# A change to a kernel

A Trainium2 kernel in raw Bass. Each change is traced through the code before it is run; then its result is given, and at the end why.

## The inputs

From the reference program:

~~~python
D_MODEL = 1024
BATCH = 1
SEQ = 256
DEPTH = 1
GRID_W = 64
CTX_LEN = 256
HEAD_DIM = 64
A_HEADS = 8
A_KV_HEADS = 2
A_GROUP = A_HEADS // A_KV_HEADS
A_WIDTH = A_HEADS * HEAD_DIM
B_HEADS = 4
B_V_DIM = 2 * HEAD_DIM
B_WIDTH = B_HEADS * B_V_DIM
N_BRANCH = 2
A_Q_COLS = A_HEADS * HEAD_DIM
A_KV_COLS = A_KV_HEADS * HEAD_DIM
B_QK_COLS = B_HEADS * 2 * HEAD_DIM
IN_SPLIT = [A_Q_COLS, A_KV_COLS, A_KV_COLS, B_QK_COLS, B_QK_COLS, B_WIDTH, D_MODEL, D_MODEL]
IN_COLS = sum(IN_SPLIT)
IN_OFFSETS = [int(v) for v in np.cumsum(IN_SPLIT)[:-1]]
ROPE_THETA = 10000.0
AXIS_PAIRS = HEAD_DIM // 4
Q_BLOCK = 128
N_EXPERTS = 32
TOP_K = 4
D_EXPERT = D_MODEL
SWIGLU_LIMIT = 7.0
SWIGLU_ALPHA = 1.702
MOE_BLOCK = 128
N_MOD = 6
EPS = 1e-6
SUBLN_EPS = 1e-5
N_HEADS_SB = 8
N_HEADS_FOX = 8
N_HEADS_MOBA = 8
BRANCH_WIDTH = 8 * HEAD_DIM
N_BRANCH_2 = 3
D_FF = 4 * D_MODEL
MOBA_BLOCK = 256
MOBA_TOPK = 3
MOBA_Q_CHUNK = 32
RMS_EPS = 1e-6
NEG_INF = -1e30
FORGET_BIAS_INIT = 2.0
def setup_inputs(seed=0):
    out = dict(first_inputs(seed))
    for name, value in second_inputs(seed + 1).items():
        if name != "x":
            out[name + "_2"] = value
    return out
def setup_inputs(seed=0):
    import zlib
    import numpy as np
    out = dict(_drawn_inputs(seed))
    spreads = {}
    factors = {'norm_attn': 4.557,
     'q_norm_a': 8.0,
     'k_norm_a': 8.0,
     'q_norm_b': 6.902,
     'k_norm_b': 7.443,
     'lambda_q1': 4.374,
     'lambda_q2': 181.104,
     'lambda_k2': 4.676,
     'subln_b': 3.871,
     'router_b': 3.994,
     'b_gate': 8.0,
     'b_up': 8.0,
     'b_down': 8.0,
     'norm_mix_2': 4.473,
     'norm_mlp_2': 9.299,
     'norm_final_2': 19.997}
    for name, (base, spread) in spreads.items():
        noise = np.random.default_rng([zlib.crc32(name.encode()), seed]).standard_normal(out[name].shape)
        drawn = base * np.exp(spread * noise) if base else spread * noise
        out[name] = __import__('jax').numpy.asarray(drawn.astype(out[name].dtype))
    for name, factor in factors.items():
        out[name] = (out[name] * factor).astype(out[name].dtype)
    return out
~~~

## The kernel

This version passes the check below. Parts that the changes do not touch are left out, as marked.

~~~python
import math
from contextlib import ExitStack
import numpy as np
import concourse.bass as bass
from concourse import mybir
F32 = mybir.dt.float32
I32 = mybir.dt.int32
ALU = mybir.AluOpType
ACT = mybir.ActivationFunctionType
AX = mybir.AxisListType
P = 128
T = 256
TT = T // P
CTX = 256
D = 1024
KC = D // P
HD = 64
# ... lines 18 to 20 left out
N_EXP, TOP_K = 32, 4
# ... lines 22 to 27 left out
RING = 6
RING2 = 4
CAP = 64
EG = 4
GROUPS = N_EXP // EG
BLK_EXP = 6
# ... lines 34 to 36 left out
W_GATE, W_OA, W_OB, W_OUT, W_MOE = 17, 21, 22, 23, 25
W_QKV2 = W_MOE + N_EXP * BLK_EXP
# ... lines 39 to 41 left out
W_UP2 = W_OUT2 + 2
W_DOWN2 = W_UP2 + 8
W_END = W_DOWN2 + 8
C_ID, C_SUF, C_STRICT, C_ULE, C_ONES, C_ADDT, C_ZERO, C_CMASK, C_NREL = (
# ... lines 46 to 69 left out
    both = np.repeat(cos, 2, axis=1)
# ... lines 71 to 77 left out
def two_blocks(nc, t, out):
    ctx = ExitStack()
    with ctx:
# ... lines 81 to 83 left out
        def sem(name):
            if name not in sems:
                sems[name] = ctx.enter_context(nc.semaphore(name))
            return sems[name]
# ... lines 88 to 93 left out
        g_moe = sb("g_moe", D)
# ... lines 95 to 100 left out
        ps_t = ctx.enter_context(nc.psum_tensor("ps", [P, 8 * 512], F32))
        def area(at, words):
            assert at + words <= ARENA
            return arena[:, at:at + words]
        def bank(b, n=512):
            return ps_t[:, 512 * b:512 * b + n]
# ... lines 107 to 114 left out
        ident = cst(C_ID)
# ... lines 116 to 202 left out
        hT2 = area(0, 2048).rearrange("p (j q) -> p j q", j=KC)
        Q2 = area(2048, 3072).rearrange("p (b c q) -> p b c q", b=3, c=4)
        K2 = area(8192, 3072).rearrange("p (b c k) -> p b c k", b=3, c=4)
        V2 = area(11264, 3072).rearrange("p (b t c) -> p b t c", b=3, t=TT)
        OT = area(14336, 3072).rearrange("p (b c q) -> p b c q", b=3, c=4)
# ... lines 208 to 210 left out
        P2 = area(18176, 768).rearrange("p (b w) -> p b w", b=2)
        PT2 = area(18944, 1536).rearrange("p (b w) -> p b w", b=4)
# ... lines 213 to 219 stand in the diff
        hid = area(6656, 8192).rearrange("p (j q) -> p j q", j=32)
        upc = [area(a, 1024).rearrange("p (t n) -> p t n", t=TT) for a in (19968, 14848)]
        upu, upv = area(20992, 256), area(21248, 256)
        up_a = [spare(n // 2)[:, 3072 + 512 * (n % 2):3584 + 512 * (n % 2)].rearrange("p (j q) -> p j q", j=4)
# ... lines 224 to 229 stand in the diff
            table, rest, last = {}, 0, {}
            for i in range(8):
                for n in UP_ORDER[i]:
# ... lines 233 to 235 left out
                    last[b] = 7 * i + UP_READ[i].index(n) + 1
            return table, last
        UP_BANK, UP_LAST = up_banks()
# ... lines 239 to 244 left out
        P_BANK = (None, 4, 5, 7, 6, 0, 1, 2)
        P_ORDER = (1, 2, 5, 6, 7, 4, 3)
        P_LAST = (1, 6, 5, 7, 2, 3, 4)
        def kind2(s):
            return ((2, 0, 1) if s < 6 else (0, 1, 2))[(s // 2) % 3]
# ... lines 250 to 256 stand in the diff
        loaded = [sem(f"block_loaded{s}") for s in range(RING)]
# ... lines 258 to 260 left out
        X["used"], X["before"] = block_used, W_MOE
        MRING = 8
# ... lines 263 to 274 left out
        def moe_loaded(k):
            s = MRING - 1 if k == ASIDE else moe_place(k) % MRING
            r = moe_ring(s)
            return sem(f"extra_loaded{s - 4}") if r is None else loaded[r]
# ... lines 279 to 283 left out
        loaded2 = [sem(f"block2_loaded{s}") for s in range(RING2)]
        used2 = sem("block2_used")
        block = ctx.enter_context(nc.Block())
        GROUP_BLOCKS = EG * BLK_EXP
        def weight_block(q, m, last=False):
# ... lines 289 to 293 left out
        def used_count(X, u, q, m, last=False):
            return u * GROUP_BLOCKS + (X["before"] + weight_block(q, m, last) + 2)
        def wq_view(i, cols=512):
            return slot(i)[:, 0:KC * cols].rearrange("p (j n) -> p j n", j=KC)
# ... lines 298 to 304 left out
        def ov_passes(e, n, body, before=None):
# ... lines 306 to 315 left out
        def _(sp_):
            passes = [None]
            def load(i, dst, src):
                j = i - W_QKV2
                if j >= RING2:
                    sp_.wait_ge(used2, j - RING2 + 1)
# ... lines 322 to 325 left out
                sp_.dma_start(dst, src).then_inc(loaded2[j % RING2] if j >= 0 else loaded[i % RING], 16)
# ... lines 327 to 350 left out
            def block_load(X, g, q, m, half, k):
                src = t[("w_gate", "w_up", "w_down")[m]][bass.ds(g * EG + q, 1), half * 512:half * 512 + 512, :]
                sp_.dma_start(moe_block(k).rearrange("p c n -> p (c n)"),
                              src.rearrange("e (p c) n -> p (e c n)", c=4)).then_inc(moe_loaded(k), 16)
            def expert_load(X, u, g, q, m, last=False):
                k = weight_block(q, m, last)
                for half in range(2):
                    sp_.wait_ge(X["used"], u * GROUP_BLOCKS + (X["before"] - MRING + k + half + 1))
# ... lines 359 to 364 left out
            def first_loads(X, u, first):
                for k in (0, 1, 2):
                    free = W_MOE - RING + k + 1 if first else u * GROUP_BLOCKS + (X["before"] - MRING + k + 2)
                    sp_.wait_ge(X["used"], free)
                    block_load(X, 0, 0, k // 2, k % 2, k)
                for k, (q, m) in ((4, (1, 0)), (6, (1, 1)), (8, (0, 2)), (10, (2, 0))):
                    for half in range(2):
# ... lines 372 to 374 left out
                        if n == 4 and first:
                            sp_.wait_ge(X["used"], W_MOE - RING + 4)
                        elif n in (7, 8) and first:
                            sp_.wait_ge(X["used"], W_MOE - RING + n - 2)
                        elif n > 8 and first:
                            sp_.wait_ge(X["used"], X["before"] - MRING + n)
                        elif not first:
                            sp_.wait_ge(X["used"], u * GROUP_BLOCKS + (X["before"] - MRING + n + 1))
# ... lines 383 to 436 left out
        def _(act):
# ... lines 438 to 444 left out
            act.activation(sigc, vec[:, V_C:V_C + 16], ACT.Sigmoid).then_inc(sem("sigc_done"), 1)
            def turned(i):
                act.wait_ge(sem("ht_tr"), 2 * i + 1)
                act.activation(hT[:, 0:4, P * i:P * i + P], bank(4 + 2 * (i % 2)).rearrange("p (j q) -> p j q", j=4),
                               ACT.Copy).then_inc(sem("ht_act"), 1)
            for i in range(4):
                act.wait_ge(sem(f"x_in{i}"), 16)
                src = xres[:, i, :] if i < 2 else ctx_in[:, i - 2, :]
# ... lines 453 to 495 left out
            for s in range(16):
# ... lines 497 to 509 left out
                else:
                    act.activation(VB[:, s - 12, :], b, ACT.Copy).then_inc(sem("proj_read"), 1)
# ... lines 512 to 524 left out
            def pt_out(k):
                act.wait_ge(sem("pt_done"), k + 1)
                b = bank(4 + k % 2)
                if k < 16:
# ... lines 529 to 531 left out
                    dst = pta(2 * (c % 2) + g)[:, :, P * qt:P * qt + P]
                    b = b.rearrange("p (k q) -> p k q", k=4)
                else:
                    act.wait_ge(sem("pv_done"), max(3, k - 16 + 1))
                    dst = ptb((k - 16) % 4)
                    b = b.rearrange("p (a b q) -> p a b q", a=2, b=2)
                act.activation(dst, b, ACT.Copy).then_inc(sem("pt_read"), 1)
            def pv_out(v):
                act.wait_ge(sem("pv_done"), v + 1)
                if v < 4:
                    act.activation(yaT[:, v, :], bank(6, T), ACT.Copy).then_inc(sem("pv_read"), 1)
                else:
                    act.activation(obuf[:, v - 4, :], bank(6, P), ACT.Copy).then_inc(sem("pv_read"), 1)
# ... lines 545 to 548 left out
            for k in range(24 + 1):
# ... lines 550 to 555 left out
                if gate_fill(k) is not None and gate_fill(k) % 2 == 1:
                    s = gate_fill(k) // 2
                    act.wait_ge(sem("gate_done"), s + 1)
                    act.activation(sig[:, s, :], bank(7), ACT.Copy).then_inc(sem("gate_read"), 1)
# ... lines 560 to 570 left out
            for s in range(8):
                act.activation(sig[:, s, :], sig[:, s, :], ACT.Sigmoid).then_inc(sem("sig_ready"), 1)
            for half in range(2):
                act.wait_ge(sem("ybt_done"), half + 1)
# ... lines 575 to 580 left out
            def norm_sum(dst, i, done, per):
                act.wait_ge(sem(done), per * (i + 1))
                act.activation(dst[:, i, :], xres[:, i, :], ACT.Square, accum_out=ss[:, i:i + 1]).then_inc(sem("ss_done"), 1)
# ... lines 584 to 613 left out
            def sigmoid_out(X, it, q):
                act.wait_ge(X["gate_min"], it * EG + (q + 1))
                act.activation(sbuf_, gbuf, ACT.Sigmoid, scale=ALPHA).then_inc(X["sig_done"], 1)
            def act_out(X, it, q):
                act.wait_ge(X["tr_done"], it * 5 + (q + 1 if q < 2 else q + 2))
                act.activation(actT, bank(3).rearrange("p (c f s) -> p c f s", c=4, f=2),
                               ACT.Copy).then_inc(X["tr_read"], 1)
            def group_act(X, it, u, last):
# ... lines 622 to 626 left out
                act.activation(WST, bank(3), ACT.Copy).then_inc(X["tr_read"], 1)
# ... lines 628 to 634 left out
            def pass_act(X, it0, u0, first):
                gather_out(X, it0)
                if first:
                    act.wait_ge(sem("bd_done"), 1)
                    act.activation(wtT[0:N_EXP, :], bank(3)[0:N_EXP, 0:T], ACT.Copy).then_inc(sem("bd_read"), 1)
# ... lines 640 to 650 left out
            def norm_out(i, tag, vcol):
                act.wait_ge(sem(tag + "_tr"), 2 * i + 1)
                for j in range(4):
                    last = act.activation(hT2[:, j, P * i:P * i + P], bank(4 + 2 * i)[:, P * j:P * j + P], ACT.Copy,
# ... lines 655 to 659 left out
                norm_out(i, "hx", V_NX2)
            def projected2(s):
# ... lines 662 to 675 stand in the diff
                    last = act.activation(K2[:, br, 2 * half:2 * half + 2, :],
                                          b.rearrange("p (c q) -> p c q", c=2), ACT.Copy)
                else:
                    last = act.activation(V2[:, br, half, :], b, ACT.Copy)
                last.then_inc(sem("proj2_read"), 1)
            for s in range(STICK_STEPS):
                projected2(s)
# ... lines 683 to 687 left out
            def stick_out(p):
                act.wait_ge(sem("pv2_done"), p + 1)
                act.activation(OT[:, 0, p, :], bank(6 + p % 2, T), ACT.Copy).then_inc(sem("ot_read"), 1)
            for p in range(4):
                act.wait_ge(sem("z_done"), p + 1)
# ... lines 693 to 696 left out
                act.activation(zs[:, 512:768].rearrange("p (h q) -> p h q", h=2), z[:, :, T:T + P],
                               ACT.Copy).then_inc(sem("z_read"), 1)
# ... lines 699 to 707 left out
                if p:
                    act.wait_ge(sem("pv2_done"), p)
# ... lines 710 to 712 left out
            def exps2(u):
                act.wait_ge(sem("mx2_done"), u + 1)
                for qt in range(2):
                    c0, n = (0, P) if qt == 0 else (P, T)
                    last = act.activation(P2[:, u % 2, c0:c0 + n], P2[:, u % 2, c0:c0 + n], ACT.Exp,
                                          bias=nmax[:, 2 * (u % 4) + qt:2 * (u % 4) + qt + 1],
                                          accum_out=lsum[:, 2 * (u % 4) + qt:2 * (u % 4) + qt + 1])
                last.then_inc(sem("ex2_done"), 1)
            def pt2_out(u):
                act.wait_ge(sem("pt2_done"), u + 1)
# ... lines 723 to 754 stand in the diff
                norm_sum(xn3, i, "x4_done", 2)
        @block.vector
        def _(dve):
            roots = [0]
            def mean_square(dst, sums, n, eps):
                dve.tensor_scalar(dst, sums, 1.0 / n, eps, ALU.mult, ALU.add).then_inc(sem("mean_ready"), 1)
# ... lines 761 to 777 left out
            for i in range(4):
# ... lines 779 to 782 left out
                src = xres[:, i, :] if i < 2 else ctx_in[:, i - 2, :]
                dve.tensor_scalar(xn4[:, i, :], src, rstd[:, i:i + 1], None, ALU.mult).then_inc(sem("xn_done"), 1)
# ... lines 785 to 819 left out
            for u in range(12):
# ... lines 821 to 831 left out
                src = raw[:, u % 2, 0:n].rearrange("p (h d) -> p h d", d=HD)
# ... lines 833 to 883 left out
            def normalise(k):
# ... lines 885 to 890 left out
                else:
# ... lines 892 to 898 left out
                    dve.scalar_tensor_tensor(prob[:, n % 4, :], prob[:, n % 4, :], linv[:, n:n + 1],
                                             prob[:, (n + 1) % 4, :], ALU.mult, ALU.subtract).then_inc(sem("pn_done"), 1)
# ... lines 901 to 926 left out
            def norm_tile(dst, i, sums, name):
                dve.wait_ge(sem("ss_done"), sums + i + 1)
                inverse_rms(rstd[:, i:i + 1], ss[:, i:i + 1], D, EPS)
                dve.drain()
                dve.tensor_scalar(dst[:, i, :], xres[:, i, :], rstd[:, i:i + 1], None, ALU.mult).then_inc(sem(name), 1)
# ... lines 932 to 1020 left out
            def gate_dve(X, u, q):
                dve.wait_ge(X["used"], used_count(X, u, q, 0))
# ... lines 1023 to 1026 left out
            def up_dve(X, it, u, q):
                dve.wait_ge(X["sig_done"], it * EG + (q + 1))
                dve.tensor_tensor(tbuf, gbuf, sbuf_, ALU.mult)
                dve.wait_ge(X["used"], used_count(X, u, q, 1))
# ... lines 1031 to 1039 left out
            def y_out(X, u, q, last=False):
                dve.wait_ge(X["used"], used_count(X, u, q, 2, last))
# ... lines 1042 to 1134 left out
            dve.scalar_tensor_tensor(fsm[:, 64:80], fsm[:, 0:16], 0.0, fsm[:, 48:64], ALU.min, ALU.subtract)
# ... lines 1136 to 1140 left out
            strict = cst(C_STRICT).unsqueeze(1).broadcast_to([P, 2, P])
            addt = cst(C_ADDT).unsqueeze(1).broadcast_to([P, 2, P])
# ... lines 1143 to 1148 stand in the diff
                    dve.wait_ge(sem("w_done"), p)
                dve.scalar_tensor_tensor(te, zs, -1.0, zs, ALU.mult, ALU.min).then_inc(sem("t_done"), 1)
# ... lines 1151 to 1159 left out
                dve.tensor_tensor(te, zs, ps_t[:, 2048:2048 + 768], ALU.subtract).then_inc(sem("s_read"), 1)
                dve.drain()
# ... lines 1162 to 1167 stand in the diff
                if u < 8:
                    dve.wait_ge(sem("cb_done"), u + 1)
# ... lines 1170 to 1180 left out
                dve.wait_ge(sem("sc2_done"), u + 1)
# ... lines 1182 to 1191 left out
                dve.tensor_scalar(nmax[:, m0:m0 + 2], linv[:, 16 + m0:18 + m0], -1.0, None,
                                  ALU.mult).then_inc(sem("mx2_done"), 1)
            def normalise2(u):
                m0 = 2 * (u % 4)
                dve.wait_ge(sem("ex2_done"), u + 1)
                dve.reciprocal(linv[:, m0:m0 + 2], lsum[:, m0:m0 + 2])
                dve.drain()
                for qt in range(2):
                    c0, n = (0, P) if qt == 0 else (P, T)
# ... lines 1201 to 1211 stand in the diff
                    dve.wait_ge(sem("g2_read"), 4 * n + s + 1)
                    dve.wait_ge(sem("l2_done"), 4 * n + s + 1)
                    if n == 0:
                        dve.tensor_tensor(m, bank(4 + s), sig2(n, s), ALU.mult).then_inc(sem("l2_read"), 1)
                    else:
                        dve.tensor_tensor(mt2, bank(4 + s), sig2(n, s), ALU.mult).then_inc(sem("l2_read"), 1)
                        dve.drain()
                        dve.tensor_tensor(m, m, mt2, ALU.add)
# ... lines 1220 to 1258 stand in the diff
                           hid[:, 4 * i:4 * i + 2, P:T], hid[:, 4 * i + 2:4 * i + 4, P:T],
                           [quarter_sums(i)[0][:, n] for n in range(4)]).then_inc(sem("tokens_ready"), 1)
            for step in up_sums(0):
                pass
            def x3_add(tt, hh):
                dve.wait_ge(sem("wo2_done"), 2 * tt + hh + 1)
                xx = xres[:, tt, 512 * hh:512 * hh + 512]
                dve.tensor_tensor(xx, bank(2 * tt + hh), xx, ALU.add).then_inc(sem("x3_done"), 1)
# ... lines 1267 to 1271 left out
            x3_add(1, 1)
# ... lines 1273 to 1290 stand in the diff
                elif n == 5:
                    last = dve.tensor_tensor(upv, p, upu, ALU.add)
                elif n == 7:
                    dve.tensor_tensor(c22, p, upv, ALU.add)
                    last = dve.tensor_tensor(upu, p, upu, ALU.add)
                elif n == 3:
# ... lines 1297 to 1299 left out
                last.then_inc(sem("up2_read"), 1)
# ... lines 1301 to 1306 left out
            for i in range(8):
                sums = up_sums(i + 1) if i < 7 else down_sums(0)
# ... lines 1309 to 1314 left out
            for i in range(1, 8):
                if i >= 2:
                    dve.wait_ge(used2, W_DOWN2 - W_QKV2 + i - 1)
# ... lines 1318 to 1346 left out
            dve.tensor_tensor(x21, x21, p4, ALU.subtract).then_inc(sem("x4_done"), 2)
# ... lines 1348 to 1355 left out
        def _(pe):
            def ready(i):
                j = i - W_QKV2
                if j >= 0:
                    pe.wait_ge(loaded2[j % RING2], 16 * (j // RING2 + 1))
                else:
                    pe.wait_ge(loaded[i % RING], 16 * (i // RING + 1))
            owed = [False]
            used_now = [block_used]
            def used():
                owed[0] = True
            def tell_used(first):
                if owed[0]:
                    first.then_inc(used_now[0], 1)
                owed[0] = False
# ... lines 1371 to 1399 left out
            def mod_transpose(n):
# ... lines 1401 to 1403 left out
                src = (modp2 if n else modp)[:, n % 2, :]
# ... lines 1405 to 1450 left out
            for s in range(16):
# ... lines 1452 to 1455 left out
                dst = bank(s % 4)
# ... lines 1457 to 1651 left out
            def halves(X, u, q, m, dst, stationary, last=False, between=None):
                for half in range(2):
# ... lines 1654 to 1663 left out
                    mm.then_inc(X["used"], 1)
# ... lines 1665 to 1779 left out
            def by_feature(dst, w, c0, src, chunks):
                for c in range(2):
                    last = product(dst[:, T * c:T * c + T],
                                   [(w[:, j, c0 + P * c:c0 + P * c + P], src[:, j, :]) for j in range(chunks)])
                return last
# ... lines 1785 to 1793 stand in the diff
                    pe.wait_ge(sem("hx_dve"), s + 1)
# ... lines 1795 to 1801 stand in the diff
                if half:
                    used()
                last.then_inc(sem("proj2_done"), 1)
            for s in range(STICK_STEPS):
                project2(s)
# ... lines 1807 to 1823 left out
            def stick_scores(p):
# ... lines 1825 to 1829 left out
                last.then_inc(sem("z_done"), 1)
            pe.wait_ge(sem("proj2_read"), STICK_STEPS)
            stick_scores(0)
            suffix = cst(C_SUF)
            for p in range(4):
# ... lines 1835 to 1848 left out
                if p >= 2:
                    pe.wait_ge(sem("ot_read"), p - 1)
# ... lines 1851 to 1858 left out
                last.then_inc(sem("pv2_done"), 1)
            def scores2(u):
                br, c = 1 + u // 8, u % 8 // 2
                if u < 8:
# ... lines 1863 to 1871 left out
                    last.then_inc(sem("cb_done"), 2)
                if u:
                    pe.wait_ge(sem("mx2_done"), u)
                if c == 0:
                    pe.wait_ge(sem("proj2_read"), 6 * br + 4)
                for r, c0, c1, key, q in head_pair(Q2[:, br, c, :], K2[:, br, c, :]):
# ... lines 1878 to 1880 left out
                        last = pe.matmul(bank(2 + r)[:, P:P + T], q[:, P:T], key, start=True, stop=True)
# ... lines 1882 to 1905 stand in the diff
                for d0, s0 in ((0, 0), (P, P), (2 * P, 2 * P)):
                    last = pe.transpose(bank(4)[:, d0:d0 + P], P2[:, u % 2, s0:s0 + P], ident)
# ... lines 1908 to 1916 stand in the diff
                ready(W_BR2 + n)
# ... lines 1918 to 1923 stand in the diff
                    last.then_inc(sem("l2_done"), 1)
            pe.wait_ge(sem("g2_read"), 12)
# ... lines 1926 to 1931 left out
            def up_product(i, n):
                j0, tile, source = {1: (0, 0, None), 2: (4, 0, None), 3: (4, 1, up_a[3]), 4: (4, 1, None),
                                    5: (0, 1, up_a[0]), 6: (0, 0, up_a[1]), 7: (0, 0, up_a[2])}[n]
                w, (t2, t3, t4) = wq_view(W_UP2 + i), up_b(i)
                b = {1: w[:, 0:4, 0:T], 2: w[:, 4:8, 0:T], 3: w[:, 4:8, T:2 * T], 4: t4, 5: w[:, 0:4, T:2 * T],
                     6: t2, 7: t3}[n]
# ... lines 1938 to 1944 stand in the diff
                if i >= 2:
                    pe.wait_ge(sem("hid_done"), 2 * (i - 1))
                for half in range(2):
                    for c in range(2):
                        for tt in range(TT):
                            f = 2 * half + c
                            last = pe.transpose(bank(4 + 2 * (i % 2) + half)[:, T * c + P * tt:T * c + P * tt + P],
                                                upc[i % 2][:, tt, P * f:P * f + P], ident)
                    last.then_inc(sem("up2_turned"), 1)
            for i in range(8):
                ready(W_UP2 + i)
                for m, n in enumerate(UP_ORDER[i]):
                    if i == 0:
# ... lines 1958 to 1960 left out
                        if n == 4:
                            norm_transpose(xn3, 1, "hy")
                            pe.wait_ge(sem("hy_act"), 2)
# ... lines 1964 to 1972 stand in the diff
                used()
            for i in range(8):
                ready(W_DOWN2 + i)
                pe.wait_ge(sem("hid_done"), 2 * i + 2)
                w = w4_view(W_DOWN2 + i)
                sa, (t2, t3, t4) = quarter_sums(i)
                def hidden(c, tt):
                    return hid[:, 4 * i + c, P * tt:P * tt + P]
                terms = {
# ... lines 1982 to 1984 left out
                    4: lambda c: (hidden(2 + c, 1), t4[:, c]),
                    5: lambda c: (sa[:, 0, c], w[:, c, 512:1024]),
                    6: lambda c: (sa[:, 1, c], t2[:, c]),
                    7: lambda c: (sa[:, 2, c], t3[:, c]),
# ... lines 1989 to 1998 stand in the diff
                        a, b = terms[n](c)
                        last = pe.matmul(bank(P_BANK[n]), a, b, start=i == 0 and c == 0, stop=i == 7 and c == 1)
                        tell_used(last)
# ... lines 2002 to 2040 left out
~~~

## The check

Each version is built for the chip and then run in the instruction-level simulator with its race detector on. The run must end, and the outputs must be finite and agree with the reference within bounds. A version can fail by a data race, a semaphore race, a deadlock, NaN or inf, wrong values, a read of memory that it has not written, or a refusal by the build. The simulator fills memory that was never written with NaN and refuses most reads of bytes that still belong to an earlier tile. The race detector takes semaphore waits and drains, with what follows from them, as order. Queue order serves between TensorE's matmuls and transposes, except in the row-tile case below; on another engine it does not order a compute instruction's write after an earlier compute instruction's read, whatever the distance. It also counts as data races, when nothing orders them, two engines on one PSUM bank and 32-partition quadrant, reads included; two matmuls from different row tiles of one tiling mode into one bank and quadrant; and two Pool instructions in which different Q7 cores both read or both write the same 16 partitions, the cores being counted from each operand's start partition. A wait on an engine's compute instruction covers its earlier compute instructions. Most reads of SBUF or PSUM bytes last written under another tensor's name are refused, padding included.

## Change 1, to the kernel above

~~~diff
--- before.py
+++ after.py
@@ -213,7 +213,7 @@
         fsm = area(21248, 128)
         ckeys = area(7936, 256)
         def sig2(n, q):
-            k = 4 * (n % 2) + q
+            k = 4 * n + q
             return area(5120 + 512 * k if k < 6 else 2048 + 512 * (k - 6), 512)
         mixT = area(8192, 2048).rearrange("p (j q) -> p j q", j=KC)
         mt2 = area(11264, 512)
@@ -224,6 +224,16 @@
                 for n in range(4)]
         def up_b(i):
             return [spare(i % 2)[:, 1024 * n:1024 * n + 1024].rearrange("p (j c) -> p j c", j=4) for n in range(3)]
+        UNITS = 8
+        UNIT_A, UNIT_B = (1, 2, 6, 7), (5, 3, 4)
+        TURNED = (0, 2, 3, 4, 5, 6, 7)
+        W_UNIT = W_QKV2 + 7
+        unit_c = [area(a, 1024).rearrange("p (t n) -> p t n", t=TT) for a in (11264, 8192)]
+        unit_p1, unit_u, unit_v = (g_moe[:, T * n:T * n + T] for n in range(3))
+        def unit_done(u, n):
+            return 7 * u + (UNIT_A + UNIT_B).index(n) + 1
+        def unit_out(u):
+            return V2[:, 2] if u == 1 else unit_c[TURNED.index(u) % 2]
         UP_ORDER = [(1, 2, 4, 6, 5, 7, 3)] + 7 * [(1, 2, 6, 5, 7, 3, 4)]
         UP_READ = [(1, 2, 6, 5, 7, 4, 3)] + 7 * [(1, 2, 6, 5, 7, 3, 4)]
         def up_banks():
@@ -250,7 +260,7 @@
         STICK_STEPS = 6
         TURN_STEP = 14
         def step_bank(s):
-            return s % 4 if s < STICK_STEPS else s % 2 if s < 28 else s - 26
+            return s % 4 if s < STICK_STEPS else s % 2
         def filler_step(u):
             return TURN_STEP + u - u // 8 if u < 16 and u % 8 < 7 else None
         block_used = sem("block_used")
@@ -662,14 +672,7 @@
                 br, kind, half = s // 6, kind2(s), s % 2
                 act.wait_ge(sem("proj2_done"), s + 1)
                 b = bank(step_bank(s))
-                if s >= 18:
-                    n, q = (s - 18) // 4, (s - 18) % 4
-                    if (n, q) == (1, 1):
-                        act.wait_ge(sem("cb_done"), 8)
-                    if (n, q) == (1, 2):
-                        act.wait_ge(sem("z_done"), 4)
-                    last = act.activation(sig2(n, q), b, ACT.Copy)
-                elif kind == 0:
+                if kind == 0:
                     last = act.activation(Q2[:, br, 2 * half:2 * half + 2, :],
                                           b.rearrange("p (c q) -> p c q", c=2), ACT.Copy, scale=HD ** -0.5)
                 elif kind == 1:
@@ -723,32 +726,80 @@
                 if u >= 4:
                     act.wait_ge(sem("pv2_done"), 4 + (u - 4) // 2 + 1)
                 act.activation(PT2[:, u % 4, :], bank(4, 384), ACT.Copy).then_inc(sem("pt2_read"), 1)
-            for u in range(16 + 2):
-                if u < 16:
-                    exps2(u)
-                if 0 <= u - 1 < 16:
+            def ot_out(v):
+                act.wait_ge(sem("pv2_done"), 4 + v + 1)
+                act.activation(OT[:, 1 + v // 4, v % 4, :], bank(6, T), ACT.Copy).then_inc(sem("ot_read"), 1)
+            def unit_copy(u, n):
+                act.wait_ge(sem("up2_done"), unit_done(u, n))
+                dst = {1: unit_p1, 6: unit_u, 5: unit_v, 3: unit_out(u)[:, 0, T:2 * T]}[n]
+                act.activation(dst, bank(0, T), ACT.Copy).then_inc(sem("unit_copied"), 1)
+            def unit_turned(t, half):
+                act.wait_ge(sem("up2_turned"), 2 * t + half + 1)
+                src = bank(7 if t < 6 else 2 + half)
+                if t == 0:
+                    last = act.activation(K2[:, 2, 2 * half:2 * half + 2, :], src.rearrange("p (c q) -> p c q", c=2),
+                                          ACT.Copy)
+                else:
+                    n, q = (t - 1) // 2, 2 * ((t - 1) % 2) + half
+                    if (n, q) == (1, 1):
+                        act.wait_ge(sem("cb_done"), 8)
+                    if (n, q) == (1, 2):
+                        act.wait_ge(sem("z_done"), 4)
+                    if (n, q) == (2, 0):
+                        act.wait_ge(sem("sc2_done"), 16)
+                    last = act.activation(sig2(n, q), src, ACT.Copy)
+                last.then_inc(sem("proj2_read"), 1)
+            def sigmoid2(n, q):
+                act.activation(sig2(n, q), sig2(n, q), ACT.Sigmoid).then_inc(sem("g2_read"), 1)
+            exps2(0)
+            for u in range(16):
+                s = filler_step(u)
+                if u:
                     pt2_out(u - 1)
-                if filler_step(u) and filler_step(u) < 26:
-                    projected2(filler_step(u))
-                if u >= 2 and u % 2 == 1:
-                    v = (u - 3) // 2
-                    act.wait_ge(sem("pv2_done"), 4 + v + 1)
-                    act.activation(OT[:, 1 + v // 4, v % 4, :], bank(6 + v % 2, T),
-                                   ACT.Copy).then_inc(sem("ot_read"), 1)
+                if u >= 3 and u % 2 == 1:
+                    ot_out((u - 3) // 2)
+                k = (s - TURN_STEP) // 2 if s else None
+                if s and s % 2 == 0:
+                    unit_copy(k, 1)
+                elif s:
+                    unit_copy(k, 5)
+                    if k - 1 in TURNED:
+                        unit_turned(TURNED.index(k - 1), 0)
+                if u + 1 < 16:
+                    exps2(u + 1)
+                if s and s % 2 == 0:
+                    unit_copy(k, 6)
+                elif s:
+                    unit_copy(k, 3)
+                    if k - 1 in TURNED:
+                        unit_turned(TURNED.index(k - 1), 1)
+            pt2_out(15)
+            unit_copy(7, 1)
+            for q in range(2):
+                sigmoid2(0, q)
+            unit_copy(7, 6)
+            sigmoid2(0, 2)
+            ot_out(7)
+            unit_copy(7, 5)
+            unit_turned(5, 0)
+            unit_copy(7, 3)
+            unit_turned(5, 1)
+            sigmoid2(0, 3)
+            for q in range(2):
+                sigmoid2(1, q)
+            for half in range(2):
+                unit_turned(6, half)
             act.drain()
-            for n in range(2):
-                for q in range(4):
-                    act.activation(sig2(n, q), sig2(n, q), ACT.Sigmoid).then_inc(sem("g2_read"), 1)
+            for q in range(2):
+                sigmoid2(1, 2 + q)
             for q in range(4):
-                act.wait_ge(sem("proj2_done"), 26 + q + 1)
-                act.wait_ge(sem("l2_read"), q + 1)
-                act.activation(sig2(2, q), bank(q), ACT.Sigmoid).then_inc(sem("g2_read"), 1)
+                sigmoid2(2, q)
             norm_sum(xn3, 0, "x3_done", 2)
             norm_out(0, "hy", V_NM2)
             norm_sum(xn3, 1, "x3_done", 2)
             norm_out(1, "hy", V_NM2)
             for s in range(16):
-                act.wait_ge(sem("up2_turned"), s + 1)
+                act.wait_ge(sem("up2_turned"), 2 * len(TURNED) + s + 1)
                 act.activation(hid[:, 2 * s:2 * s + 2, :].rearrange("p j q -> p (j q)"), bank(4 + s % 4),
                                ACT.Copy).then_inc(sem("hid_done"), 1)
             for i in range(TT):
@@ -1143,6 +1194,40 @@
             def diagonals(a):
                 return (a[:, 0:512].rearrange("p (h q) -> p h q", h=2)[:, :, 0:P],
                         a[:, 512:768].rearrange("p (h q) -> p h q", h=2))
+            def weight_sums(i, quarters, out, minus=False):
+                (b11, b12, b21, b22), (t2, t3, t4) = quarters, out
+                j = i - W_QKV2
+                dve.wait_ge(loaded2[j % RING2], 16 * (j // RING2 + 1))
+                dve.tensor_tensor(t3, b22, b12, ALU.subtract)
+                dve.drain()
+                yield
+                dve.tensor_tensor(b12, b12, b11, ALU.subtract)
+                dve.drain()
+                yield
+                dve.tensor_tensor(t2, b22, b12, ALU.subtract)
+                dve.drain()
+                yield
+                dve.tensor_tensor(t4, *((b21, t2) if minus else (t2, b21)), ALU.subtract).then_inc(sem("sums_ready"), 1)
+                yield
+            def token_sums(a11, a12, a21, a22, out):
+                s1, s2, s3, s4 = out
+                dve.drain()
+                dve.tensor_tensor(s1, a21, a22, ALU.add)
+                dve.drain()
+                dve.tensor_tensor(s2, s1, a11, ALU.subtract)
+                dve.drain()
+                dve.tensor_tensor(s3, a11, a21, ALU.subtract)
+                last = dve.tensor_tensor(s4, a12, s2, ALU.subtract)
+                return last
+            def feature_quarters(i):
+                w = wq_view(i)
+                return w[:, 0:4, 0:T], w[:, 0:4, T:2 * T], w[:, 4:8, 0:T], w[:, 4:8, T:2 * T]
+            def feature_sums():
+                token_sums(hT2[:, 0:4, 0:P], hT2[:, 4:8, 0:P], hT2[:, 0:4, P:T], hT2[:, 4:8, P:T],
+                           up_a).then_inc(sem("tokens_ready"), 1)
+            def unit_sums(u):
+                return weight_sums(W_UNIT + u, feature_quarters(W_UNIT + u), up_b(u), True) if u < UNITS else iter(())
+            first_unit = unit_sums(0)
             for p in range(4):
                 dve.wait_ge(sem("z_read"), p + 1)
                 if p:
@@ -1162,6 +1247,12 @@
                 for d in diagonals(te):
                     last = dve.tensor_tensor(d, d, addt, ALU.add)
                 last.then_inc(sem("d_done"), 1)
+                if p == 0:
+                    dve.wait_ge(sem("hx_act"), 2)
+                    feature_sums()
+                if p >= 2:
+                    next(first_unit)
+                    next(first_unit)
             zmask = const[:, C_ZERO:C_ZERO + T]
             def scores2(u):
                 cm = CM[:, u % 2]
@@ -1201,11 +1292,35 @@
                     last = dve.tensor_scalar(P2[:, u % 2, c0:c0 + n], P2[:, u % 2, c0:c0 + n],
                                              linv[:, m0 + qt:m0 + qt + 1], None, ALU.mult)
                 last.then_inc(sem("pn2_done"), 1)
+            def unit_part(u, n):
+                dve.wait_ge(sem("up2_done"), unit_done(u, n))
+                dve.wait_ge(sem("unit_copied"), 4 * u + (1 if n == 2 else 3))
+                c = unit_out(u)
+                dst, add = {2: (c[:, 0, 0:T], unit_p1), 7: (c[:, 1, T:2 * T], unit_v), 4: (c[:, 1, 0:T], unit_u)}[n]
+                dve.tensor_tensor(dst, bank(1, T), add, ALU.add).then_inc(sem("up2_read"), 1)
             scores2(0)
+            sums = None
             for u in range(16):
+                s = filler_step(u)
                 if u + 1 < 16:
                     scores2(u + 1)
-                normalise2(u)
+                k = (s - TURN_STEP) // 2 if s else None
+                if s and s % 2 == 0:
+                    sums = unit_sums(k + 1)
+                    normalise2(u)
+                    unit_part(k, 2)
+                elif s:
+                    unit_part(k, 7)
+                    normalise2(u)
+                else:
+                    normalise2(u)
+                if s:
+                    next(sums, None)
+                    next(sums, None)
+                if s and s % 2:
+                    unit_part(k, 4)
+            for n in (2, 7, 4):
+                unit_part(7, n)
             for n in range(3):
                 for s in range(4):
                     m = mixT[:, 2 * s:2 * s + 2, :].rearrange("p j q -> p (j q)")
@@ -1220,39 +1335,12 @@
                         dve.drain()
             dve.drain()
             dve.sem_inc(sem("mix_done"), 1)
-            def weight_sums(i, quarters, out):
-                (b11, b12, b21, b22), (t2, t3, t4) = quarters, out
-                j = i - W_QKV2
-                dve.wait_ge(loaded2[j % RING2], 16 * (j // RING2 + 1))
-                dve.tensor_tensor(t3, b22, b12, ALU.subtract)
-                dve.drain()
-                yield
-                dve.tensor_tensor(b12, b12, b11, ALU.subtract)
-                dve.drain()
-                yield
-                dve.tensor_tensor(t2, b22, b12, ALU.subtract)
-                dve.drain()
-                yield
-                dve.tensor_tensor(t4, t2, b21, ALU.subtract).then_inc(sem("sums_ready"), 1)
-                yield
             def up_sums(i):
-                w = wq_view(W_UP2 + i)
-                return weight_sums(W_UP2 + i, (w[:, 0:4, 0:T], w[:, 0:4, T:2 * T], w[:, 4:8, 0:T], w[:, 4:8, T:2 * T]),
-                                   up_b(i))
+                return weight_sums(W_UP2 + i, feature_quarters(W_UP2 + i), up_b(i))
             def down_sums(i):
                 w = w4_view(W_DOWN2 + i)
                 return weight_sums(W_DOWN2 + i, (w[:, 0:2, 0:512], w[:, 0:2, 512:1024], w[:, 2:4, 0:512],
                                                  w[:, 2:4, 512:1024]), quarter_sums(i)[1])
-            def token_sums(a11, a12, a21, a22, out):
-                s1, s2, s3, s4 = out
-                dve.drain()
-                dve.tensor_tensor(s1, a21, a22, ALU.add)
-                dve.drain()
-                dve.tensor_tensor(s2, s1, a11, ALU.subtract)
-                dve.drain()
-                dve.tensor_tensor(s3, a11, a21, ALU.subtract)
-                last = dve.tensor_tensor(s4, a12, s2, ALU.subtract)
-                return last
             def mlp_sums(i):
                 dve.wait_ge(sem("hid_done"), 2 * i + 2)
                 token_sums(hid[:, 4 * i:4 * i + 2, 0:P], hid[:, 4 * i + 2:4 * i + 4, 0:P],
@@ -1273,18 +1361,17 @@
             norm_tile(xn3, 1, 8, "hy_xn")
             norm_out(1, "hy", V_NM2)
             dve.wait_ge(sem("hy_act"), 2)
-            token_sums(hT2[:, 0:4, 0:P], hT2[:, 4:8, 0:P], hT2[:, 0:4, P:T], hT2[:, 4:8, P:T],
-                       up_a).then_inc(sem("tokens_ready"), 1)
+            feature_sums()
             def up_part(i, n):
                 c = upc[i % 2]
                 c11, c12, c21, c22 = c[:, 0, 0:T], c[:, 0, T:2 * T], c[:, 1, 0:T], c[:, 1, T:2 * T]
                 p = bank(UP_BANK[i, n][0], T)
-                dve.wait_ge(sem("up2_done"), 7 * i + UP_ORDER[i].index(n) + 1)
+                dve.wait_ge(sem("up2_done"), 7 * UNITS + 7 * i + UP_ORDER[i].index(n) + 1)
                 if n == 1:
                     last = dve.tensor_copy(upu, p)
                 elif n == 2:
                     if i >= 2:
-                        dve.wait_ge(sem("up2_turned"), 2 * (i - 1))
+                        dve.wait_ge(sem("up2_turned"), 2 * len(TURNED) + 2 * (i - 1))
                     last = dve.tensor_tensor(c11, p, upu, ALU.add)
                 elif n == 6:
                     last = dve.tensor_tensor(upu, p, upu, ALU.add)
@@ -1785,9 +1872,7 @@
             def project2(s):
                 kind, half = kind2(s), s % 2
                 i = W_QKV2 + s // 2
-                if s >= 28:
-                    pe.wait_ge(sem("mx2_done"), 16)
-                elif s >= 4:
+                if s >= 4:
                     pe.wait_ge(sem("proj2_read"), s - 3 if s < STICK_STEPS else s - 1)
                 if s < 2:
                     pe.wait_ge(sem("hx_act"), s + 1)
@@ -1795,7 +1880,7 @@
                 ready(i)
                 w = wq_view(i)
                 b = bank(step_bank(s))
-                if kind < 2 or s >= 18:
+                if kind < 2:
                     last = by_feature(b, w, T * half, hT2, KC)
                 else:
                     last = product(b, [(hT2[:, j, P * half:P * half + P], w[:, j, :]) for j in range(KC)])
@@ -1882,24 +1967,91 @@
                 last.then_inc(sem("sc2_done"), 2)
             def weighted2(v):
                 pe.wait_ge(sem("pt2_read"), 2 * v + 2)
-                pe.wait_ge(sem("ot_read"), 4 + v - 1)
+                pe.wait_ge(sem("ot_read"), 4 + v)
                 br = 1 + v // 4
-                if v % 4 == 0:
+                if v == 0:
                     pe.wait_ge(sem("proj2_read"), 6 * br + 6)
+                if v == 4:
+                    pe.wait_ge(sem("up2_read"), 6)
+                    pe.wait_ge(sem("unit_copied"), 8)
                 for kc in range(2):
                     for hh in range(2):
                         h = 2 * (v % 4) + hh
                         pt = PT2[:, (2 * v + hh) % 4, :]
-                        dst = bank(6 + v % 2, T)[64 * hh:64 * hh + 64, :]
+                        dst = bank(6, T)[64 * hh:64 * hh + 64, :]
                         last = pe.matmul(dst if kc == 0 else dst[:, P:T], V2[:, br, kc, HD * h:HD * h + HD],
                                          pt[:, 0:T] if kc == 0 else pt[:, T:T + P], start=kc == 0, stop=kc == 1)
                 last.then_inc(sem("pv2_done"), 1)
+            def unit_product(u, n):
+                j0, tile, source = {1: (0, 0, None), 2: (4, 0, None), 3: (4, 1, up_a[3]), 4: (4, 1, None),
+                                    5: (0, 1, up_a[0]), 6: (0, 0, up_a[1]), 7: (0, 0, up_a[2])}[n]
+                w, (t2, t3, t4) = wq_view(W_UNIT + u), up_b(u)
+                b = {1: w[:, 0:4, 0:T], 2: w[:, 4:8, 0:T], 3: w[:, 4:8, T:2 * T], 4: t4, 5: w[:, 0:4, T:2 * T],
+                     6: t2, 7: t3}[n]
+                a = hT2[:, j0:j0 + 4, P * tile:P * tile + P] if source is None else source
+                if n == 1:
+                    ready(W_UNIT + u)
+                if n in (1, 2):
+                    if u == 0:
+                        pe.wait_ge(sem("proj2_read"), TURN_STEP + n - 2)
+                    elif n == 1:
+                        pe.wait_ge(sem("unit_copied"), 4 * u)
+                    else:
+                        pe.wait_ge(sem("up2_read"), 3 * u)
+                elif n in (6, 5, 3):
+                    pe.wait_ge(sem("unit_copied"), 4 * u + {6: 1, 5: 2, 3: 3}[n])
+                    if n == 6:
+                        pe.wait_ge(sem("sums_ready"), u + 1)
+                        pe.wait_ge(sem("tokens_ready"), 1)
+                else:
+                    pe.wait_ge(sem("up2_read"), 3 * u + {7: 1, 4: 2}[n])
+                dst = bank(0 if n in (1, 6, 5, 3) else 1, T)
+                for j in range(4):
+                    last = pe.matmul(dst, a[:, j, :], b[:, j, :], start=n in (1, 2, 7) and j == 0,
+                                     stop=j == 3, skip_group_check=n not in (1, 2, 7))
+                    if j == 0:
+                        tell_used(last)
+                last.then_inc(sem("up2_done"), 1)
+                if n == 4:
+                    used()
+            def unit_turn(t, half):
+                u = TURNED[t]
+                pe.wait_ge(sem("up2_read"), 3 * u + 3)
+                pe.wait_ge(sem("unit_copied"), 4 * u + 4)
+                if t == 6:
+                    pe.wait_ge(sem("mx2_done"), 16)
+                    pe.wait_ge(sem("proj2_read"), TURN_STEP + 2 * t)
+                elif (t, half) == (0, 0):
+                    pe.wait_ge(sem("ot_read"), 4)
+                else:
+                    pe.wait_ge(sem("proj2_read"), TURN_STEP + 2 * t + half)
+                b = bank(7 if t < 6 else 2 + half)
+                for c in range(2):
+                    for tt in range(TT):
+                        f = 2 * half + c
+                        last = pe.transpose(b[:, T * c + P * tt:T * c + P * tt + P],
+                                            unit_out(u)[:, tt, P * f:P * f + P], ident)
+                last.then_inc(sem("up2_turned"), 1)
+            def unit_half(s):
+                u = (s - TURN_STEP) // 2
+                if s % 2 == 0:
+                    for n in UNIT_A:
+                        unit_product(u, n)
+                    return
+                t = TURNED.index(u - 1) if u - 1 in TURNED else None
+                unit_product(u, 5)
+                if t is not None:
+                    unit_turn(t, 0)
+                unit_product(u, 3)
+                if t is not None:
+                    unit_turn(t, 1)
+                unit_product(u, 4)
             scores2(0)
             for u in range(16):
                 if u % 2 and u + 1 < 16:
                     scores2(u + 1)
                 if filler_step(u):
-                    project2(filler_step(u))
+                    unit_half(filler_step(u))
                 pe.wait_ge(sem("pn2_done"), u + 1)
                 if u:
                     pe.wait_ge(sem("pt2_read"), u)
@@ -1908,9 +2060,9 @@
                 last.then_inc(sem("pt2_done"), 1)
                 if u >= 2 and u % 2 == 0:
                     weighted2(u // 2 - 1)
-            project2(28)
+            unit_half(28)
             weighted2(7)
-            project2(29)
+            unit_half(29)
             pe.wait_ge(sem("pt2_read"), 16)
             pe.wait_ge(sem("ot_read"), 12)
             for n in range(3):
@@ -1918,6 +2070,9 @@
                 for s in range(4):
                     if n:
                         pe.wait_ge(sem("l2_read"), 4 * (n - 1) + s + 1)
+                    if n == 0 and s == 2:
+                        unit_turn(6, 0)
+                        unit_turn(6, 1)
                     last = by_feature(bank(4 + s), w4_view(W_BR2 + n), T * s, OT[:, n], 4)
                     if s == 3:
                         used()
@@ -1938,7 +2093,7 @@
                 a = hT2[:, j0:j0 + 4, P * tile:P * tile + P] if source is None else source
                 at, free = UP_BANK[i, n]
                 if free:
-                    pe.wait_ge(sem("up2_read"), free)
+                    pe.wait_ge(sem("up2_read"), 3 * UNITS + free)
                 product(bank(at, T), [(a[:, j, :], b[:, j, :]) for j in range(4)]).then_inc(sem("up2_done"), 1)
             def up_turn(i):
                 pe.wait_ge(sem("sq_done"), i + 1)
@@ -1964,9 +2119,9 @@
                             pe.wait_ge(sem("hy_dve"), 2)
                             pe.wait_ge(sem("x3_done"), 4)
                         if n == 6:
-                            pe.wait_ge(sem("tokens_ready"), 1)
+                            pe.wait_ge(sem("tokens_ready"), 2)
                     if m == 2:
-                        pe.wait_ge(sem("sums_ready"), i + 1)
+                        pe.wait_ge(sem("sums_ready"), UNITS + i + 1)
                     up_product(i, n)
                     if i and m == 1:
                         up_turn(i - 1)
@@ -1989,10 +2144,10 @@
                 }
                 for m, n in enumerate(P_ORDER if i < 7 else P_LAST):
                     if m == (2 if i < 7 else 1):
-                        pe.wait_ge(sem("sums_ready"), 8 + i + 1)
-                        pe.wait_ge(sem("tokens_ready"), 1 + i + 1)
+                        pe.wait_ge(sem("sums_ready"), UNITS + 8 + i + 1)
+                        pe.wait_ge(sem("tokens_ready"), 2 + i + 1)
                     if i == 0 and P_BANK[n] in UP_LAST and P_BANK[n] < 4:
-                        pe.wait_ge(sem("up2_read"), UP_LAST[P_BANK[n]])
+                        pe.wait_ge(sem("up2_read"), 3 * UNITS + UP_LAST[P_BANK[n]])
                     if i == 0 and P_BANK[n] >= 4:
                         pe.wait_ge(sem("hid_done"), 9 + P_BANK[n])
                     for c in range(2):
~~~

### Trace

1. Hunks in order.
- `sig2`: k = 4n+q, so twelve 512-word areas.
- New `unit_*` names in V2[:,0], K2[:,0], V2[:,2] and `g_moe`.
- `step_bank` loses its s >= 28 case.
- ACT: gate copies leave `projected2`; `ot_out`, `unit_copy`, `unit_turned` and `sigmoid2` are new; `up2_turned` is offset by 14.
- DVE: `weight_sums` and `token_sums` move up, `first_unit` runs in the stick loop, `unit_part` is new, and counts gain 56.
- PE: `unit_product` (banks 0, 1), `unit_turn` (banks 7, 2, 3), `weighted2` on bank 6 only, and offsets of 24 on `up2_read`, 8 on `sums_ready`, 1 on `tokens_ready`.

2. Algebra. s1=a21+a22, s2=s1-a11, s3=a11-a21, s4=a12-s2. t1=b12-b11, t2=b22-t1, t3=b22-b12; with `minus`, t4=b21-t2. Bank 0 holds p1, then p1+p6, then +p5, then +p3, which is c12. Bank 1 holds p2, and c11 = p2+`unit_p1`. Product 7 restarts bank 1, and c22 = p7+`unit_v` = p7+p1+p6+p5. Product 4 adds, and c21 = p7+a22(b21-t2)+`unit_u`. All four quarters are right and all of `unit_out` is written before a transpose.

3. Accumulation bits. Does a later `start=False` add? The Trainium skill's PSUM page says a matmul without `first_mm` adds where the bit is set, and reads do not change bits. Product 1 sets bank 0's 256 columns. Products 2 and 7 start bank 1. Nothing else printed starts a group in banks 0 or 1 between them, and `skip_group_check` is given for 6, 5, 3, 4. They add as meant.

4. Bank 0 and 1 handshakes. `unit_copied` in unit u goes 4u+1 (1), +2 (6), +3 (5), +4 (3). PE waits 4u+1 before 6, +2 before 5, +3 before 3, and 4(u+1) before the next 1. `up2_read` goes 3u+1 (2), +2 (7), +3 (4); PE waits +1 before 7, +2 before 4, 3(u+1) before the next 2. Unit 0 waits `proj2_read` 13 and 14, the reads of steps 12 (bank 0) and 13 (bank 1). No two engines share either bank.

5. Is `unit_p1` overwritten while DVE reads it? Copy (u,1) follows product (u,1), after product (u-1,4), which waited for `up2_read` 3(u-1)+2; part 2 is before that. `unit_u` is last read by part 4; product (u,2) waited for 3u before product 6. `unit_v` is read by part 7, covered too.

6. Weight sums. Unit u's block is j=7+u. `first_unit` has four yields, two at p=2 and two at p=3, so `sums_ready` reaches 1. It needs `loaded2[3]` at 32, hence `used2` 4, told by step 8's product. Steps 6 to 13 lie in left-out lines; whether step 8 precedes any PE wait on that DVE point is not printed. For unit k+1 the block j=8+k needs `used2` 5+k, block 4+k, told by the first matmul of block 5+k, which precedes unit k+1. With u=7 there is no step and `sums` survives to u=8. Unit 7's sums finish at step 27.

7. Does DVE changing b12 in place disturb PE or the loader? Products 1 and 2 read b11 and b21. Product 6 waits for `sums_ready` before 5 reads b12. The loader waits `used2`, told after that. `up_b(u+1)` was last read by unit u-1's product 4, which `unit_part(u-1, 4)` waited for. Drains separate the dependent sums. The definition of `spare` is left out; its earlier use there cannot be judged.

8. Token sums. `feature_sums` starts with a drain covering DVE's half of hT2, and `hx_act` 2 covers ACT's. PE waits `tokens_ready` 1; the second call makes 2, and the MLP calls 3+i, as PE waits.

9. Output areas. `unit_c[0]` is V2[:,0] and `unit_c[1]` is K2[:,0], both of branch 0; the first write follows `up2_done`, after the stick products. Unit 3 (index 2) reuses area 0 after unit 0's transposes in unit 1. V2[:,2] is read by `weighted2(4)` after `up2_read` 6 and `unit_copied` 8. K2[:,2] gives `proj2_read` 16, the count `scores2(8)` waits for (6*2+4), reached in step 17, long before u=7.

10. `sig2` areas. k=5 covers ckeys (7936): `cb_done` 8. k=6,7 cover Q2[:,0]: `z_done` 4. k=8 to 11 are 3072 to 5120, Q2 branches 1 and 2: `sc2_done` 16 before t=5, reached by `scores2(14)` in PE's u=13. mixT (8192 to 10240) is first written after `l2_done` 1, past turn t=5. mt2 (11264) waits `l2_done` 5, past `unit_turn(6)`.

11. Does ACT read its own unfinished copy in the sigmoids before the drain? The copy of (n,q) makes `proj2_read` 17+4n+q. `unit_copy(7, 1)` waits a PE product issued after turn (4,1), which waited for 23. Sigmoids (0,0) to (1,1) need at most 22. (1,2), (1,3) and n=2 stand after `act.drain()`. Order holds, and `g2_read` stays in (n,q) sequence.

12. Banks 7, 6, 2, 3. The first turn waits `ot_read` 4, later ones the previous copy. `weighted2(v)` waits 4+v, the last read of bank 6. `unit_turn(6, …)` waits `mx2_done` 16 and `proj2_read` 26; the latter also frees bank 7 for s=3 of n=0. wo2's banks 2 and 3 follow `g2_read` 12, after both t=6 copies.

13. Cycle hunt. u=0: ACT copies 1, then exps2(1), then 6; DVE runs scores2(1), normalise2(0), part 2; PE's product 7 gets its 1. u=3: PE runs 5, turn 0, 3, turn 1, 4; ACT copies 5, takes turn 0, runs exps2(4), copies 3, takes turn 1; DVE's part 7 needs only copy 5. Tail: `weighted2(7)` needs `ot_read` 11 from ot_out(6) at ACT's u=15; part (7,7) needs 31, copy 5, before product 4; turn 6 needs `up2_read` 24 and `unit_copied` 32, both issued without waiting on it. ACT waits 13 and 14 of `up2_turned`, which PE gives after only banks 4 and 5 are filled. No cycle.

14. Later counts. 7 products by 8 units is 56; reads 24; turns 14; sums 8, matching `7 * UNITS`, `3 * UNITS`, `2 * len(TURNED)` and `UNITS + 8 + i + 1`.

15. Weighing. Nothing printed fails. The riskiest new access is the early write to `spare`, closed as far as visible by `dve.wait_ge(sem("hx_act"), 2)`, which follows PE's MoE work. Next are the sigmoids before the drain, closed by `pe.wait_ge(sem("proj2_read"), TURN_STEP + 2 * t + half)`. A pass is forecast, the doubt resting on left-out lines.

Verdict before the run: it passes the check (chance of passing: 82 in 100).

### Result

The version passed the check. It also gave the right result on a Trainium2 chip.

## Why change 1 passed

A near version failed with a data race:

~~~text
PsumBankConflict: PSUM bank conflict (core 0): PE WRITE(ps) and the earlier Activation READ(ps) both use PSUM bank 7, partitions 0-31, and nothing orders them: the earlier instruction is Activation instruction #507 and engine PE is only synchronized with Activation instructions through #506.
Prior Instruction I-1888 : ACT Activation wait:S[up2_turned]>=12 out=[dt.float32@arena_set+3584:[[21504, 128], [1, 512]]] in=[dt.float32@ps_set+3584:[[4096, 128], [1, 512]], 0, 1, 0] func=ActivationFunctionType.Copy  update:S[proj2_read]++1
[cut]
~~~

From that version to this one:

~~~diff
--- before.py
+++ after.py
@@ -2021,4 +2021,5 @@
                 if t == 6:
                     pe.wait_ge(sem("mx2_done"), 16)
+                    pe.wait_ge(sem("proj2_read"), TURN_STEP + 2 * t)
                 elif (t, half) == (0, 0):
                     pe.wait_ge(sem("ot_read"), 4)
~~~

The fragile place is PSUM bank 7 between the last unit turn and the first branch product. `unit_turn` puts turns t < 6 in bank 7, and ACT empties it in `unit_turned`. PE then issues `unit_turn(6, 0)` and `unit_turn(6, 1)` into banks 2 and 3, then writes `bank(4 + s)` with s = 3, which is bank 7.

After 14 projection reads and 12 turn copies, `proj2_read` is 26, exactly `TURN_STEP + 2 * t` for t = 6. That wait covers the last copy out of bank 7. The waits on `ot_read` 12 and `pt2_read` 16 do not: ACT issues `ot_out(7)` and `pt2_out(15)` before `unit_turned(5, 1)`.

The near version lacks only that line. Its message names the ACT read waiting `up2_turned` >= 12, which is t = 5, half = 1. Its output, arena word 3584, is `sig2(2, 1)`, k = 9. PE was ordered only through #506, one short of this read, #507. The PE instruction is not named; it is likely the s = 3 product.

The Trainium skill's PSUM page gives the rule: semaphore-guard each bank and quadrant between engines. The message applies it. In the kernel before the change, bank 7 held `weighted2` outputs, and the wait for `ot_read` 12 protected it.

The trace in hindsight. The forecast was right. Step 12 decided it: it said that the `proj2_read` 26 wait "also frees bank 7 for s=3 of n=0", the very order whose absence failed the near version. Recounting gives 26 for `proj2_read`, 24 for `up2_read`, 32 for `unit_copied` and 11 for `ot_read` at `weighted2(7)`, as traced. Step 6 left steps 6 to 13 open and step 7 left `spare` open, both on left-out lines; the pass settles them for the simulator. Step 15's closing of the `spare` write also leaned on unseen PE waits. It ranked that write first rather than bank 7.

To carry over. When a change moves the last users of a PSUM bank to other banks, check that the next TensorE write to the old bank is still ordered after its last ScalarE read, for example by a wait for that read's semaphore count or for a later one that covers it; that wait may now stand in a call which itself uses different banks.
